# A change to a kernel

A Trainium2 kernel in raw Bass. Each change is traced through the code before it is run; then its result is given, and at the end why.

## The inputs

From the reference program:

~~~python
D_MODEL = 1024
BATCH = 1
SEQ = 256
DEPTH = 1
N_HEADS = 8
HEAD_DIM = 64
ATTN_WIDTH = N_HEADS * HEAD_DIM
ROPE_THETA = 10000.0
MOBA_BLOCK = 256
MOBA_TOPK = 3
Q_CHUNK = 64
SSM_GROUP_SIZE = 16
SSM_GROUPS = 32
SSM_WIDTH = SSM_GROUPS * SSM_GROUP_SIZE
SSM_STATE = 64
DT_MIN = 0.001
DT_MAX = 0.1
IN_WIDTH = SSM_WIDTH + 3 * ATTN_WIDTH + 2 * D_MODEL
N_EXPERTS = 32
TOP_K = 4
D_FF = D_MODEL
SWIGLU_ALPHA = 1.702
SWIGLU_LIMIT = 7.0
MOE_BLOCK = 128
NORM_EPS = 1e-6
NEG_INF = -1e30
DEPTH_2 = 2
NEG_INF_2 = -1e30
TINY = 1e-30
D_FF_2 = 2816
Q_BLOCK = 128
MLA_HEADS = 8
MLA_NOPE = 64
MLA_ROPE = 32
MLA_V = 64
MLA_Q_LORA = 256
MLA_KV_LORA = 128
GLA_HEADS = 4
GLA_DK = 64
GLA_DV = 128
GLA_GATE_RANK = 16
GLA_GATE_TAU = 16.0
GLA_CHUNK = 64
NSA_HEADS = 16
NSA_KV_GROUPS = 4
NSA_HEAD_DIM = 64
NSA_CMP_LEN = 32
NSA_CMP_STRIDE = 16
NSA_CMP_HIDDEN = 128
NSA_SEL_LEN = 64
NSA_TOP_N = 16
NSA_WINDOW = 512
NSA_Q_BLOCK = 64
NSA_FORCE_SCORE = 1e4
HY_IN = sum(HY_SPLITS)
def setup_inputs(seed=0):
    out = dict(first_inputs(seed))
    for name, value in second_inputs(seed + 1).items():
        if name != "x":
            out[name + "_2"] = value
    return out
def setup_inputs(seed=0):
    import zlib
    import numpy as np
    out = dict(_drawn_inputs(seed))
    spreads = {}
    factors = {'ffn_post_g': 3.179,
     'ssm_lam_re': 200.0,
     'b_gate': 8.0,
     'b_up': 8.0,
     'b_down': 8.0,
     'ffn_norm_2': 3.745,
     'mix_norm_2': 3.271,
     'mla_q_norm_2': 8.0,
     'mla_kv_norm_2': 8.0,
     'gla_b_a_2': 3.35,
     'gla_out_norm_2': 7.688,
     'nsa_pos_k_2': 21.42,
     'final_norm_2': 22.846,
     'nsa_pos_v_2': 23.142,
     'ssm_c_re': 4.657}
    for name, (base, spread) in spreads.items():
        noise = np.random.default_rng([zlib.crc32(name.encode()), seed]).standard_normal(out[name].shape)
        drawn = base * np.exp(spread * noise) if base else spread * noise
        out[name] = jnp.asarray(drawn.astype(out[name].dtype))
    for name, factor in factors.items():
        out[name] = (out[name] * factor).astype(out[name].dtype)
    return out
~~~

## The kernel

This version passes the check below. Parts that the changes do not touch are left out, as marked.

~~~python
from contextlib import ExitStack
import numpy as np
import concourse.bass as bass
from concourse import mybir
F32 = mybir.dt.float32
F32R = mybir.dt.float32r
BF16 = mybir.dt.bfloat16
I32 = mybir.dt.int32
ALU = mybir.AluOpType
ACT = mybir.ActivationFunctionType
AX_X = mybir.AxisListType.X
P = 128
S = 256
TT = S // P
D = 1024
KT = D // P
# ... lines 17 to 19 left out
E = 32
# ... lines 21 to 23 left out
STEP_COLS = 256
# ... lines 25 to 32 left out
MOE_RING = 9
# ... lines 34 to 41 left out
FFN_STEPS = DFF2 // STEP_COLS
# ... lines 43 to 49 left out
HEADS, HD = 8, 64
# ... lines 51 to 55 left out
NSA_H, NSA_G = 16, 4
CMP_LEN, CMP_STRIDE, CMP_HID = 32, 16, 128
N_CMP = (S - CMP_LEN) // CMP_STRIDE + 1
SLOT = STEP_WIDTH
# ... lines 60 to 78 left out
    at, out = 0, {}
# ... lines 80 to 83 left out
PARAM_AT, PARAM_W = offsets(PARAMS)
CONST_AT, CONST_W = offsets(CONSTS)
ANGLE_AT, ANGLE_W = offsets([(n, w) for n, _, _, w in ANGLES])
# ... lines 87 to 89 left out
HYA = Q_LORA + KV_LORA + MLA_ROPE + GLA_RANK
# ... lines 91 to 116 left out
    def wait(self, at=None):
        self.engine.wait_ge(self.sem, self.n if at is None else at)
NSA_ORDER = (2, 0, 1, 3, 4)
class Item:
    def __init__(self, src, width, slot, free, landed):
        self.src, self.width, self.slot, self.free, self.landed = src, width, slot, free, landed
class Part:
    def __init__(self, src, lo, width, slot, at, free, sem, landed):
        self.src, self.lo, self.width, self.slot, self.at, self.free, self.sem, self.landed = src, lo, width, slot, at, free, sem, landed
# ... lines 126 to 129 left out
def plan_ring(sig):
    freed = [None] * 3
    landed = [0] * 3
    plan, order = {}, []
    turn = 0
    def item(name, src, width, done, slot=None):
        nonlocal turn
        if slot is None:
            slot = turn % 3
            turn += 1
        landed[slot] += 16
        plan[name] = Item(src, width, slot, freed[slot], landed[slot])
        order.append(plan[name])
        freed[slot] = done
# ... lines 144 to 155 left out
        plan[name] = Part(src, lo, width, slot, 2048 * sub, held[slot, sub], sems[slot, sub], count[slot, sub])
# ... lines 157 to 161 left out
        g, kt = divmod(i, KT)
# ... lines 163 to 168 left out
    for slot in (0, 2):
        landed[slot] = count[slot, 0]
# ... lines 171 to 175 left out
    landed[0], freed[0] = count[0, 0], (sig["merge_ready"], 3)
    turn = 1
# ... lines 178 to 181 left out
    before = list(order)
    freed = [(sig["moe_gu"], len(MOE_PLAN[0].events))] * 3
    order.clear()
    turn = 0
    def ffn(q):
        base = FFN_STEPS * q
# ... lines 188 to 190 left out
    for j in range(4):
        item(f"hy{j}", ("hy_in", j), HYA * KT if j == 0 else 4096, (sig["proj_ready"], 8 + 2 * j + 2))
        if j == 1:
            item("lora", ("lora", 0), 2 * 768 + 1024, (sig["lora_ready"], 8))
    for j in range(2):
# ... lines 196 to 207 stand in the diff
    lo, hi = PARAM_AT[name]
    return k["params"][:, lo + (a or 0):(lo + b if b is not None else hi)]
def con(k, name, a=None, b=None):
    lo, hi = CONST_AT[name]
    return k["consts"][:, lo + (a or 0):(lo + b if b is not None else hi)]
# ... lines 213 to 216 left out
def cond_scalar(k, act):
    s = k["sig"]
    act.wait_ge(s["cond_loaded"], 16)
    act.activation(k["cond"][:, 0:KT], k["cond"][:, 2 * KT:3 * KT], ACT.Sigmoid).then_inc(s["cond_sig"], 1)
# ... lines 221 to 235 left out
    g, part = divmod(j, 3)
    it = k["plan"][f"ada{j}"]
    bank = k["ps"][(4, 0, 1)[g]]
    pe.wait_ge(k["landed"][it.slot], it.landed)
    for kk, kt in enumerate(ADA_PARTS[part]):
# ... lines 241 to 246 left out
    g, kt = divmod(i, KT)
    it = k["plan"][f"step{i}"]
# ... lines 249 to 251 left out
        at = it.at + c * 512
        mm = pe.matmul(bank[32 * c:32 * c + 32, :], k["cond"][:, KT + kt:KT + kt + 1].to_broadcast([P, 32]), k["ring"][it.slot][:, at:at + 512], start=kt == 0, stop=kt == KT - 1)
    mm.then_inc(s["ada_ready"], 1)
def ada_vector(k, dve, g):
    s, vs = k["sig"], k["vs"]
    if g == 0:
        it, at = k["plan"]["ada2"], 2 * ADA_GROUP
    else:
        it = k["plan"][f"tail{g}"]
        at = it.at
        dve.wait_ge(it.sem, it.landed)
    r, bank = k["ada_r"][:, g, :], k["ps"][(4, 0, 1)[g]]
    bias, gain = (k["ring"][it.slot][:, at + i * 512:at + (i + 1) * 512] for i in range(2))
# ... lines 265 to 268 left out
    if plus:
        lo, hi = plus
        vs.mark(dve.scalar_tensor_tensor(out=r[lo:hi, :], in0=r[lo:hi, :], scalar=1.0, in1=gain[lo:hi, :], op0=ALU.add, op1=ALU.mult))
    if times:
        lo, hi = times
# ... lines 274 to 280 left out
        mm = pe.matmul(k["ps"][6][:, 4 * c:4 * c + 4], k["ada_r"][:, 0, c * P:(c + 1) * P], con(k, "ident")[:, 0:P:32], start=True, stop=True)
# ... lines 282 to 287 left out
    at = 4 * (kt % 4) + kt // 4
# ... lines 289 to 303 left out
    at = (2 + 2 * g) * D + c * 512
    act.wait_ge(s["wide_ready"], i + 1)
    act.activation(k["rows"][:, at:at + 512], k["ps"][wide_bank(i)][:, :], ACT.Copy).then_inc(s["wide_read"], 1)
def angles_vector(k, dve):
# ... lines 308 to 311 left out
    ang, turns, tmp = k["rope"][:, 0, :], k["rope"][:, 1, :], k["rope"][:, 2, :]
    for name, col, freq, w in ANGLES:
        lo, hi = ANGLE_AT[name]
# ... lines 315 to 324 left out
    for part in (PI_HI, PI_MID, PI_LO):
# ... lines 326 to 341 left out
def norm_stats_scalar(k, act, i):
    s = k["sig"]
    for t in range(TT):
        act.wait_ge(s["x_ready"], 2 * i + t + 1)
        act.activation(k["xn"][:, t, :], k["x"][:, t, :], ACT.Square, accum_out=k["ss"][:, t:t + 1]).then_inc(s["sumsq"], 1)
    act.wait_ge(s["meansq"], i + 1)
# ... lines 348 to 358 stand in the diff
    s, vs = k["sig"], k["vs"]
    dve.wait_ge(s["sumsq"], 2 * i + 2)
    dve.tensor_scalar(k["ss"][:, 2:4], k["ss"][:, 0:2], 1.0 / D, EPS, ALU.mult, ALU.add).then_inc(s["meansq"], 1)
    dve.wait_ge(s["root"], i + 1)
    if squared:
        vs.mark(dve.reciprocal(k["ss"][:, 4:6], k["ss"][:, 2:4]))
        vs.wait()
# ... lines 366 to 380 stand in the diff
    for b in range(2):
        act.wait_ge(s["xT_ready"], b + 1)
        for kk in range(2):
# ... lines 384 to 386 left out
        ins.then_inc(s["hT_act"], 1)
def first_norm_vector(k, dve):
    s = k["sig"]
    dve.wait_ge(s["gcol_done"], 1)
    for b in range(2, 4):
        dve.wait_ge(s["xT_ready"], b + 1)
        for kk in range(2):
            kt = 2 * b + kk
            gain, shift = modulation(k, kt)
            ins = dve.tensor_scalar(k["hT"][:, kt, :], k["ps"][b][:, kk * S:(kk + 1) * S], gain, shift, ALU.mult, ALU.add)
        ins.then_inc(s["hT_dve"], 1)
# ... lines 398 to 404 stand in the diff
        act.wait_ge(s["xT_ready"], 4 * i + b + 1)
        for kk in range(2):
            kt = 2 * b + kk
            ins = act.activation(k["hT_hi"][:, kt, :], turn_bank(k, b, i)[:, kk * S:(kk + 1) * S], ACT.Copy, scale=gain[:, kt:kt + 1])
    ins.then_inc(s["hT_act"], 1)
def ffn_norm_vector(k, dve, i, gain, half):
    s = k["sig"]
    dve.wait_ge(s["hT_act"], 2 * i + half + 1)
    for b in range(2 * half, 2 * half + 2):
        for kk in range(2):
            kt = 2 * b + kk
            ins = dve.scalar_tensor_tensor(out=k["hT_lo"][:, kt, :], in0=turn_bank(k, b, i)[:, kk * S:(kk + 1) * S], scalar=gain[:, kt:kt + 1],
                                           in1=k["hT_hi"][:, kt, :].bitcast(F32), op0=ALU.mult, op1=ALU.subtract)
    ins.then_inc(s["hT_dve"], 1)
def norm_rows_vector(k, dve, i):
    s = k["sig"]
    vs = k["vs"]
    dve.wait_ge(s["sumsq"], 2 * i + 2)
    dve.tensor_scalar(k["ss"][:, 2:4], k["ss"][:, 0:2], 1.0 / D, EPS, ALU.mult, ALU.add).then_inc(s["meansq"], 1)
    dve.wait_ge(s["root"], i + 1)
    vs.mark(dve.reciprocal(k["ss"][:, 4:6], k["ss"][:, 2:4]))
# ... lines 426 to 440 stand in the diff
    for b in range(2 * half, 2 * half + 2):
        for kk in range(2):
            for t in range(TT):
                kt = 2 * b + kk
                mm = pe.transpose(turn_bank(k, b, i)[:, (kk * 2 + t) * P:(kk * 2 + t + 1) * P], k["x"][:, t, kt * P:(kt + 1) * P], con(k, "ident"))
        mm.then_inc(s["xT_ready"], 1)
def norm_turn_tensor(k, pe, i):
    s = k["sig"]
    pe.wait_ge(s["xn_ready"], 2 * i + 2)
    for b in range(4):
        for kk in range(2):
            for t in range(TT):
# ... lines 453 to 481 stand in the diff
        dst = dsts[j]
        u = base + 2 * j + t
        eng.wait_ge(s["proj_ready"], u + 1)
        d = dst[:, t, :]
        bank = k["ps"][banks[u % len(banks)]][:, 0:d.shape[1]]
        if norm is not None:
            eng.wait_ge(s["xn_ready"], 2 * norm + 2)
        scale = k["ss"][:, 4 + t:5 + t] if norm is not None else 1.0
        if t == 0:
            eng.activation(d, bank, ACT.Copy, scale=scale).then_inc(s["proj_act"], 1)
        elif norm is not None:
            eng.tensor_scalar(d, bank, scale, None, ALU.mult).then_inc(s["proj_dve"], 1)
        else:
            eng.tensor_copy(d, bank).then_inc(s["proj_dve"], 1)
def rows_read_scalar(k, act, dsts, j):
    s = k["sig"]
    for t, done in enumerate((s["proj_act"], s["proj_dve"])):
        act.wait_ge(s["proj_ready"], 2 + 2 * j + t + 1)
        act.activation(dsts[j][:, t, :], k["ps"][2 + t][:, :], ACT.Copy).then_inc(done, 1)
class Entry:
    def __init__(self, names, ncols, base, norm, at, rooms, ready):
        self.names, self.ncols, self.base, self.norm, self.at, self.rooms, self.ready = names, ncols, base, norm, at, rooms, ready
# ... lines 504 to 511 left out
def in_weights_high(k, act, e, j, half):
    s = k["sig"]
    it = k["plan"][e.names[j]]
    act.wait_ge(k["landed"][it.slot], it.landed)
    for sem, at in e.ready(k, j, half):
        act.wait_ge(sem, at)
    act.activation(in_high(k, e, j, half), in_plain(k, e, j, half), ACT.Copy).then_inc(s["in_w_hi"], 1)
def in_weights_low(k, dve, e, j, half):
    s = k["sig"]
    dve.wait_ge(s["in_w_hi"], e.at + 2 * j + half + 1)
    low_part(dve, in_low(k, e, j, half), in_plain(k, e, j, half), in_high(k, e, j, half)).then_inc(s["in_w_lo"], 1)
def in_products_tensor(k, pe, e, j, t, half):
    s = k["sig"]
    n, u = e.ncols[j], e.base + 2 * j + t
    pe.wait_ge(s["in_w_hi"], e.at + 2 * j + half + 1)
    pe.wait_ge(s["in_w_lo"], e.at + 2 * j + half + 1)
    if half == 0 and j >= 2:
        pe.wait_ge(s["proj_act"] if t == 0 else s["proj_dve"], (u - 4) // 2 + 1)
    if j == 0 and t == 0:
        pe.wait_ge(s["hT_act"], 2 * e.norm + half + 1)
        pe.wait_ge(s["hT_dve"], 2 * e.norm + half + 1)
    for kk in range(4):
        kt = 4 * half + kk
        h = [k[part][:, kt, t * P:(t + 1) * P] for part in ("hT_hi", "hT_lo")]
        w = [part(k, e, j, half)[:, kk * n:(kk + 1) * n] for part in (in_high, in_low)]
        mm = split_product(pe, k["ps"][u % 4][:, 0:n], h, w, kt == 0, kt == KT - 1)
    if half == 1:
        mm.then_inc(s["proj_ready"], 1)
def in_first_tensor(k, pe, e):
    s = k["sig"]
    n = e.ncols[0]
    pe.wait_ge(s["in_w_hi"], e.at + 1)
    pe.wait_ge(s["hT_act"], 2 * e.norm + 1)
    def term(h, w):
        for kt in range(4):
            for t in range(TT):
                pe.matmul(k["ps"][(e.base + t) % 4][:, 0:n], k[h][:, kt, t * P:(t + 1) * P], w(k, e, 0, 0)[:, kt * n:(kt + 1) * n], start=h == "hT_hi" and w is in_high and kt == 0, stop=False)
    term("hT_hi", in_high)
    stream_turn_tensor(k, pe, e.norm, 1)
    pe.wait_ge(s["in_w_lo"], e.at + 1)
    term("hT_hi", in_low)
    pe.wait_ge(s["hT_dve"], 2 * e.norm + 1)
    term("hT_lo", in_high)
def u_tensor(k, pe, b):
    s = k["sig"]
    it = k["plan"]["w_u"]
# ... lines 558 to 560 left out
        for kt in range(KT):
# ... lines 562 to 564 left out
def rope_rotate(eng, steps, dst, src, nh, half, cos, sin, tmp):
    p = cos.shape[0]
    a, b, c, d = (tmp[0:p, i, 0:nh * half].rearrange("p (h x) -> p h x", h=nh) for i in range(4))
    cb, sb = spread(cos, nh), spread(sin, nh)
    lo, hi = src[:, :, 0:half], src[:, :, half:2 * half]
    steps.mark(eng.tensor_tensor(a, lo, cb, ALU.mult))
    steps.mark(eng.tensor_tensor(b, hi, sb, ALU.mult))
    steps.mark(eng.tensor_tensor(c, hi, cb, ALU.mult))
    steps.mark(eng.tensor_tensor(d, lo, sb, ALU.mult))
    steps.wait()
    steps.mark(eng.tensor_tensor(dst[:, :, 0:half], a, b, ALU.subtract))
    steps.mark(eng.tensor_tensor(dst[:, :, half:2 * half], c, d, ALU.add))
    steps.wait()
def angle(k, table, name, p=P):
    lo, hi = ANGLE_AT[name]
# ... lines 580 to 605 left out
def ssm_mix_vector(k, dve):
# ... lines 607 to 638 left out
    plus, minus, neg_im, tmp = ssm_mixed(k)
# ... lines 640 to 643 left out
def ssm_mix_ends_vector(k, dve):
    vs = k["vs"]
    plus, minus, neg_im, tmp = ssm_mixed(k)
# ... lines 647 to 707 left out
    at = 4096 + 1024 * (i % 2)
# ... lines 709 to 765 left out
    lo = PARAM_AT["d_skip"][0]
# ... lines 767 to 770 left out
    it = k["plan"]["ssm_b"]
# ... lines 772 to 791 left out
        for n_, (c, trig, part) in enumerate(((0, 0, 0), (1, 1, 1), (2, 0, 1), (2, 1, 0))):
# ... lines 793 to 797 left out
        j, at = divmod(m, 2 * KT)
        half, t, kt = at // KT, at // 4 % 2, at // KT * 4 + at % 4
        it = k["plan"][f"qkv{2 * j + half}"]
# ... lines 801 to 805 left out
        lo = it.at + (kt % 4) * 512
        mm = pe.matmul(k["ps"][2 + u % 2][:, :], k["hT"][:, kt, t * P:(t + 1) * P], k["ring"][it.slot][:, lo:lo + 512], start=kt == 0, stop=kt == KT - 1)
# ... lines 808 to 825 left out
    it = k["plan"]["w_glu"]
# ... lines 827 to 863 left out
        for src, n, col in pieces:
# ... lines 865 to 874 left out
        src = k["ps"][b % 4][0:n, 0:cols]
# ... lines 876 to 882 left out
    for src, n, col in pieces:
        p = src.shape[0]
        mm = pe.transpose(k["ps"][bank][0:n, col:col + p], src, con(k, "ident")[0:p, 0:p])
# ... lines 886 to 889 left out
    src = k["ps"][bank][0:n, 0:cols]
    eng.wait_ge(s["heads_T"], ready)
    if scalar:
        eng.activation(dst, src, ACT.Copy, scale=gain[0] if gain else 1.0).then_inc(s["heads_T_act"], 1)
# ... lines 894 to 903 left out
        u.n, u.pair, u.banks = first_batch + n, pair, 2 * ((first_banks + n) % 3)
# ... lines 905 to 914 left out
    mask, ident = k["mask_b"][:, 0, :], k["mask_b"][:, 1, :]
    def masks(u, banks):
        ends = [[banks[side][:, lo + keys - P:lo + keys] for side in range(2)] for lo, keys in ((0, P), (P, S))]
# ... lines 918 to 931 left out
        banks = [k["ps"][u.banks + side] for side in range(2)]
        for lo, keys, t in ((0, P, 0), (P, S, 1)):
# ... lines 934 to 953 left out
        end = u.last and u.cmp is None
# ... lines 955 to 976 left out
        if after is not None and n in after:
# ... lines 978 to 985 left out
        banks = k["banks"][:, u.banks:u.banks + 2, :]
# ... lines 987 to 1013 left out
        if fill is not None and n in fill:
# ... lines 1015 to 1074 left out
        g, at = h // (NSA_H // NSA_G), 3 * h
# ... lines 1076 to 1085 left out
MERGE_SPLITS = ["hT", 0, 1, "ys", 2, 3, "ya", *range(4, 12), *(f"out{i}" for i in range(4))]
# ... lines 1087 to 1092 left out
    lo = merge_columns(p)
    return k["ring"][k["plan"][merge_item(p)].slot][:, lo:lo + 2048]
def merge_low(k, p):
    slot, lo = k["plan"][merge_item(p)].slot, merge_columns(p)
# ... lines 1097 to 1104 left out
        it = k["plan"][f"merge0_{p}"]
        act.wait_ge(it.sem, it.landed)
    else:
        it = k["plan"][merge_item(p)]
# ... lines 1109 to 1148 left out
    hi, lo = merge_high(k, p), merge_low(k, p)
    for kk in range(4):
        kt = 4 * (r % 2) + kk if r < 2 else kk
# ... lines 1152 to 1170 left out
    for kk in range(4):
# ... lines 1172 to 1177 left out
        ("turn", 0): lambda: first_gate_tensor(k, pe, 0, "m_hi", False),
# ... lines 1179 to 1185 left out
        for kk in range(2):
# ... lines 1187 to 1194 left out
        for kk in range(2):
# ... lines 1196 to 1201 left out
        for kk in range(2):
# ... lines 1203 to 1235 left out
    hi, lo = merge_high(k, f"out{2 * half + c}"), merge_low(k, f"out{2 * half + c}")
    for kk in range(4):
        w = [part[:, kk * 512:(kk + 1) * 512] for part in (hi, lo)]
        h = [cat_part(k, part, 4 * c + kk)[:, t * P:(t + 1) * P] for part in range(2)]
        mm = split_product(pe, k["ps"][4 + 2 * half + t][:, :], h, w, c == 0 and kk == 0, c == 1 and kk == 3)
# ... lines 1241 to 1254 left out
    for half in range(2):
# ... lines 1256 to 1305 left out
        self.names, self.at, self.kts, self.base = names, at, kts, base
# ... lines 1307 to 1312 left out
def out_high(k, c, half, kt, n=1):
    if half == 0:
        slot = k["plan"][c.names[kt // 4]].slot
# ... lines 1316 to 1319 left out
def out_plain(k, c, half, kt, n=1):
    return k["ring"][k["plan"][c.names[half]].slot][:, kt * 512:(kt + n) * 512]
def out_low(k, c, half, kt, n=1):
    return k["rests"][k["plan"][c.names[half]].slot][:, kt * 512:(kt + n) * 512]
def out_weights_high(k, act, c, half, chunks=slice(0, 4)):
    s = k["sig"]
    for name in c.names:
        it = k["plan"][name]
# ... lines 1328 to 1330 left out
def out_weights_low(k, dve, c, half, chunks=slice(0, 4)):
# ... lines 1332 to 1338 left out
    for kt in kts:
# ... lines 1340 to 1370 left out
        half, t = divmod(u, 2)
# ... lines 1372 to 1378 left out
        half, t = divmod(u, 2)
        dve.wait_ge(done, u + 1)
        g = k["rows"][:, row * D + half * 512:row * D + (half + 1) * 512]
        vs.mark(dve.tensor_tensor(k["xn"][:, t, half * 512:(half + 1) * 512], src(half, t), g, ALU.mult))
# ... lines 1383 to 1385 left out
    vs.mark(dve.tensor_tensor(k["ss"][:, 0:2], k["ss4"][:, :, 0], k["ss4"][:, :, 1], ALU.add))
# ... lines 1387 to 1741 left out
def split_product(pe, out, left, right, start, stop):
    pe.matmul(out, left[0], right[0], start=start, stop=False)
    pe.matmul(out, left[0], right[1], start=False, stop=False)
    return pe.matmul(out, left[1], right[0], start=False, stop=stop)
def low_part(dve, lo, x, hi):
    return dve.tensor_tensor(lo, x, hi.bitcast(F32), ALU.subtract)
# ... lines 1748 to 1812 left out
def moe_tensor(k, pe, sweep, part="whole"):
# ... lines 1814 to 1880 left out
    def bring_back(u, t):
# ... lines 1882 to 1885 left out
        base = moe_back(plan, u, t)
# ... lines 1887 to 1932 left out
def moe_add_vector(k, dve, plan, u, t, done):
    s = k["sig"]
    v = 2 * u.n + t
    base = moe_back(plan, u, t)
# ... lines 1937 to 2018 left out
def moe_scalar(k, act, sweep, part="whole", ends=False):
# ... lines 2020 to 2022 left out
    def gathered(g):
        q = max(g - 1, 0)
        lo, hi = gather_columns(g)
# ... lines 2026 to 2080 left out
def moe_sync(k, sp, sweep):
    s = k["sig"]
    e = {}
    for n in range(len(MOE_AHEAD), len(MOE_STREAM)):
# ... lines 2085 to 2099 left out
        if n == MOE_TAIL[0]:
# ... lines 2101 to 2103 left out
            for lo in (0, half):
                for c, m in enumerate(MOE_TAIL):
                    landed = k["moe_landed"][m % MOE_RING] if lo else s["late_loaded"]
                    sp.dma_start(k["pieces"][m % MOE_RING][:, lo:lo + half], k["src"]["moe"][bass.ds(MOE_PIECES * e[p] + 4 + c, 1), :, lo:lo + half].rearrange("o p n -> (o p) n")).then_inc(landed, 16)
            continue
        if n == MOE_TAIL[1]:
# ... lines 2110 to 2116 stand in the diff
def ffn_acts(k, part, m):
    return k[part if m < FFN_LAST else part.replace("act", "last")][:, :, :]
def down_free(q, m):
    return downs_at(q, 0 if m == FFN_LAST else m)
def ffn_tensor(k, pe, q, nxt=None):
    s = k["sig"]
    base = FFN_STEPS * q
    half_kt = KT // 2
    def first_half():
        i = FFN_NORM[q]
        pe.wait_ge(s["hT_act"], 2 * i + 1)
        if base >= 1:
            pe.wait_ge(s["act_ready"], base)
# ... lines 2130 to 2136 left out
        pe.wait_ge(s["ffn_w_lo"], 2 * base + 1)
        term("hT_hi", "ffn_lo")
        pe.wait_ge(s["hT_dve"], 2 * i + 1)
        term("hT_lo", "ffn_hi").then_inc(s["gu_ready"], 1)
# ... lines 2141 to 2160 left out
    def turn(m):
# ... lines 2162 to 2202 left out
def downs_at(q, m):
    return 2 + (FFN_STEPS + 3) * q + m
# ... lines 2205 to 2210 left out
def ffn_vector(k, dve, q, gain):
    s, vs = k["sig"], k["vs"]
    base = FFN_STEPS * q
    def weights_low(m, piece):
        ffn_weights_low(k, dve, q, m, piece)
    def swiglu(m):
        n = base + m
        banks = [k["ps"][2 * (n % 2) + t] for t in range(TT)]
# ... lines 2219 to 2255 left out
def ffn_add_vector(k, dve, q, u):
    s = k["sig"]
    t, half = quarters(q < 3)[u]
    dve.wait_ge(s["down_done"], downs_at(q, FFN_STEPS - 1) + u + 1)
    x = k["x"][:, t, half * 512:(half + 1) * 512]
    dve.scalar_tensor_tensor(out=x, in0=k["ps"][4 + 2 * half + t][:, :], scalar=0.5, in1=x, op0=ALU.mult, op1=ALU.add).then_inc(s["x_ready"], 1)
# ... lines 2262 to 2271 left out
def ffn_scalar(k, act, q, gain, following=None):
    s = k["sig"]
    base = FFN_STEPS * q
    def weights_high(m, piece):
        ffn_weights_high(k, act, q, m, piece)
    def sigmoid(m):
        n = base + m
        act.wait_ge(s["gu_ready"], 2 * n + 2)
        for t in range(TT):
            ins = act.activation(k["sg"][:, t * STEP_COLS:(t + 1) * STEP_COLS], k["ps"][2 * (n % 2) + t][:, 0:STEP_COLS], ACT.Sigmoid, scale=k["ss"][:, 4 + t:5 + t])
        ins.then_inc(s["sig_ready"], 1)
    def turned_high(m):
        n = base + m
        act.wait_ge(s["actT_ready"], n + 1)
        act.wait_ge(s["down_done"], down_free(q, m))
        act.activation(ffn_acts(k, "act_hi", m).rearrange("p a b -> p (a b)"), k["ps"][2 * (n % 2)][:, :], ACT.Copy).then_inc(s["actT_hi"], 1)
    i = FFN_NORM[q]
    ffn_norm_scalar(k, act, i, gain, 0)
    if q == 0:
        weights_high(0, 1)
    ffn_norm_scalar(k, act, i, gain, 1)
    weights_high(1, 0)
    stream_squares_scalar(k, act, i)
    act.wait_ge(s["xn_ready"], 2 * i + 2)
    sigmoid(0)
    weights_high(1, 1)
    for m in range(FFN_STEPS):
        if m < FFN_LAST:
            weights_high(m, 2)
        turned_high(m)
        if m + 1 < FFN_LAST:
            weights_high(m + 2, 0)
            sigmoid(m + 1)
            weights_high(m + 2, 1)
        elif m + 1 == FFN_LAST:
            weights_high(m + 1, 2)
            if q == 1:
                ffn_weights_high(k, act, 2, 0, 0)
            sigmoid(m + 1)
            if q == 1:
                ffn_weights_high(k, act, 2, 0, 1)
            if following is not None:
                following()
# ... lines 2315 to 2360 left out
HY_BASE = 8
# ... lines 2362 to 2444 left out
def mla_rows(k, eng, steps, t, done, tmp):
# ... lines 2446 to 2448 left out
    cos, sin = angle(k, k["cos"], f"m{t}"), angle(k, k["sin"], f"m{t}")
# ... lines 2450 to 2619 left out
def gla_squares_scalar(k, act):
    s = k["sig"]
    act.wait_ge(s["gla_o"], 2)
    for t in range(TT):
        for h in range(GLA_H):
            act.activation(k["rsig2"][:, t, h * P:(h + 1) * P], gla_rows(k, t, h), ACT.Square,
                           accum_out=k["small"][:, 16 + 4 * t + h:17 + 4 * t + h]).then_inc(s["small_sq"], 1)
# ... lines 2627 to 2632 left out
def mla_turn_tensor(k, pe, j):
    s = k["sig"]
    if j < 2:
        pe.wait_ge(s["rows_dve"], 3)
        pe.wait_ge(s["rows_pool"], 1)
        pe.wait_ge(s["proj_act"] if j == 0 else s["proj_dve"], HY_BASE // 2 + 3)
    elif j < 6:
        mla_turned(k, pe, j - 2)
    else:
        pe.wait_ge(s["proj_act"] if j == 6 else s["proj_dve"], HY_BASE // 2 + 4)
# ... lines 2643 to 2653 left out
def gla_turned_scalar(k, act):
    s = k["sig"]
    for b in range(2):
        act.wait_ge(s["heads_T"], HY_T + 15 + b)
        act.activation(gla_turn_jobs(k)[1][b][0], k["ps"][b][:, :], ACT.Copy).then_inc(s["heads_T_act"], 1)
def gla_turned_vector(k, dve):
    s = k["sig"]
    for b in range(2):
        dve.wait_ge(s["heads_T_act"], HY_HALF + 7 + b + 1)
        hi, lo = gla_turn_jobs(k)[1][b]
        low_part(dve, lo, k["ps"][b][:, :], hi).then_inc(s["heads_T_dve"], 1)
# ... lines 2665 to 2679 stand in the diff
    kd = k["kd"][:, t, w, :, :, :]
    rows = (k["nkv"], k["nwv"])[w]
    rope_rotate(eng, steps, kd[:, :, 0, :], rows[:, t, 0:NSA_G * HD].rearrange("p (h x) -> p h x", h=NSA_G), NSA_G, HD // 2, cos, sin, tmp)
    steps.mark(eng.tensor_copy(kd[:, :, 1, :], kd[:, :, 0, :]))
    steps.wait()
# ... lines 2685 to 2689 left out
def nsa_turn_jobs(k):
    jobs, reads = [], []
    def four(tile, dst, tiles, *gain):
        for b in range(tiles // 2):
# ... lines 2694 to 2711 stand in the diff
    w = k["ring"][k["plan"]["nsa_c"].slot]
    pe.wait_ge(s["cmp_blk"], 8)
# ... lines 2714 to 2719 left out
def cmp_heads_tensor(k, pe):
    s = k["sig"]
# ... lines 2722 to 2728 stand in the diff
    pe.wait_ge(s["cmp_hid"], 2)
    for h in range(0, NSA_H, 2):
        quad, g = 32 * (h // 2 % 4), h // (NSA_H // NSA_G)
        mm = pe.matmul(k["ps"][7][quad:quad + 32, h // 8 * HD:(h // 8 + 1) * HD], k["hid_v"][:, g, :, :].rearrange("p a b -> p (a b)"), w[:, at + HD:at + 2 * HD], start=True, stop=True)
    mm.then_inc(s["cmp_kv"], 1)
# ... lines 2734 to 2801 left out
def cmp_weights_vector(k, dve):
# ... lines 2803 to 2820 left out
    vs.wait()
    vs.mark(dve.tensor_scalar(k["cs"][:, :, :], k["cs"][:, :, :], TINY, None, ALU.max))
# ... lines 2823 to 2829 stand in the diff
        dve.tensor_tensor(k["cp"][:, t, :, 0:N_CMP], k["cp"][:, t, :, 0:N_CMP], spread_last(k["cs"][:, t, :], N_CMP), ALU.mult).then_inc(s["cmp_p"], 1)
def cmp_shares_vector(k, dve):
# ... lines 2832 to 2842 stand in the diff
    act.wait_ge(s["cmp_h"], 1)
    for c in range(2):
        act.activation(k["hidT"][:, c, :], k["ps"][4 + c][:, 0:NSA_G * N_CMP], ACT.Sigmoid).then_inc(s["cmp_sig"], 1)
# ... lines 2846 to 2850 left out
def program(nc, src, out):
    ctx = ExitStack()
    with ctx:
        def sem(name):
            return ctx.enter_context(nc.semaphore(name))
        k = {"src": src}
        k["sig"] = {n: sem(n) for n in SIGNALS}
        k["landed"] = [sem(f"landed{i}") for i in range(3)]
# ... lines 2859 to 2861 left out
        k["banks"] = ctx.enter_context(nc.psum_tensor("bank", [P, 8, 512], F32))
        k["ps"] = [k["banks"][:, i, :] for i in range(8)]
        def place(stack, name, shape, dt=F32):
            t = stack.enter_context(nc.sbuf_tensor(name, shape, dt))
            k[name] = t
            return t
# ... lines 2868 to 2877 left out
        ring = [place(ctx, f"slot{i}", [P, SLOT]) for i in range(3)]
# ... lines 2879 to 2887 left out
        a.close()
        a = ExitStack()
# ... lines 2890 to 2895 stand in the diff
        a = ExitStack()
        place(a, "work_first", [P, 2048])
# ... lines 2898 to 2944 left out
        mix = ExitStack()
# ... lines 2946 to 3018 left out
        ffn = ExitStack()
# ... lines 3020 to 3023 left out
        place(ffn, "act_hi", [P, STEP_TILES, S], F32R)
        k["final_row"] = work[:, 512:1536]
        ffn.close()
# ... lines 3027 to 3033 stand in the diff
        second["cat_lo"] = k["hT_r"]
        place2(hy, second, "mk", [P, TT, 768])
        a = ExitStack()
# ... lines 3037 to 3057 left out
        second["rsig"], second["rsig2"] = k["xn"][:, :, 0:512], k["xn"][:, :, 512:1024]
        hy.close()
# ... lines 3060 to 3069 stand in the diff
            place2(a, third, name, shape)
        a.close()
        a = ExitStack()
# ... lines 3073 to 3085 left out
        moba, mla, nsa = moba_batches(f), mla_batches(second), nsa_batches(third)
# ... lines 3087 to 3091 left out
        def _(sp):
# ... lines 3093 to 3130 left out
        def _(act):
# ... lines 3132 to 3217 left out
            out_weights_high(second, act, HY_OUT, 1)
            act.wait_ge(s["out_ready"], 5)
# ... lines 3220 to 3236 stand in the diff
            out_weights_high(third, act, NSA_OUT, 0)
            nsa_turn_read(third, act, 8, 0)
            attend_scalar(third, act, nsa)
            out_weights_high(third, act, NSA_OUT, 1)
            act.wait_ge(s["out_ready"], 9)
# ... lines 3242 to 3247 left out
        def _(dve):
# ... lines 3249 to 3325 left out
            dve.wait_ge(s["xn_ready"], 2 * HY_IN.norm + 2)
# ... lines 3327 to 3342 left out
            ffn_vector(k, dve, 1, gain["ffn", 1])
            for u in range(3):
                ffn_add_vector(k, dve, 1, u)
# ... lines 3346 to 3367 stand in the diff
            cmp_weights_vector(third, dve)
            nsa_turn_read(third, dve, 7, 4)
# ... lines 3370 to 3372 left out
            dve.wait_ge(s["proj_dve"], NSA_BASE // 2 + 5)
# ... lines 3374 to 3387 left out
        def _(pe):
# ... lines 3389 to 3462 left out
                          after={2: lambda: gla_turn_tensor(second, pe), 3: first_products})
            out_rest_tensor(second, pe, HY_OUT, 2, 4)
# ... lines 3465 to 3471 stand in the diff
            for j in range(2):
# ... lines 3473 to 3478 stand in the diff
            cmp_heads_tensor(third, pe)
            nsa_project_tensor(third, pe, 3, 0)
# ... lines 3481 to 3483 left out
            turn_one(third, pe, turns[3], 4)
            nsa_turned(third, pe, 2)
# ... lines 3486 to 3494 stand in the diff
            nsa_project_tensor(third, pe, 4, 0)
            pe.wait_ge(s["rows_pool"], 3)
# ... lines 3497 to 3515 left out
        def _(pool):
# ... lines 3517 to 3579 left out
def layout(a):
# ... lines 3581 to 3607 left out
    ends = np.zeros(P, p2.dtype)
# ... lines 3609 to 3644 left out
    ns = w["nsa_w_in_2"]
# ... lines 3646 to 3654 left out
def kernel(**inputs):
# ... lines 3656 to 3659 left out
    src = {n: nc.dram_tensor(f"in_{n}", v.shape, mybir.dt.from_np(v.dtype), kind="ExternalInput").ap() for n, v in arrays.items()}
# ... lines 3661 to 3664 left out
~~~

## The check

Each version is built for the chip and then run in the instruction-level simulator with its race detector on. The run must end, and the outputs must be finite and agree with the reference within bounds. A version can fail by a data race, a semaphore race, a deadlock, NaN or inf, wrong values, a read of memory that it has not written, or a refusal by the build. The simulator fills memory that was never written with NaN and refuses most reads of bytes that still belong to an earlier tile.

## Change 1, to the kernel above

~~~diff
--- before.py
+++ after.py
@@ -196,12 +196,13 @@
         item(f"hy_out{j}", ("hy_out", j), 4096, (sig["out_ready"], 4 + 2 * j + 2))
     ffn(1)
     ffn(2)
+    even, odd, small = (turn % 3, (turn + 1) % 3, (turn + 2) % 3)
     for at, j in enumerate(NSA_ORDER):
-        item(f"nsa{j}", ("nsa_in", j), 4096, (sig["proj_ready"], 16 + 2 * at + 2))
+        item(f"nsa{j}", ("nsa_in", j), 4096, (sig["proj_ready"], 16 + 2 * at + 2), slot=(even, odd)[at % 2])
         if at == 1:
-            item("nsa_c", ("nsa_c", 0), 4096 + 384 + 128, (sig["cmp_kv"], 2))
+            item("nsa_c", ("nsa_c", 0), 4096 + 384 + 128, (sig["cmp_kv"], 2), slot=small)
     for j in range(2):
-        item(f"nsa_out{j}", ("nsa_out", j), 4096, (sig["out_ready"], 8 + 2 * j + 2))
+        item(f"nsa_out{j}", ("nsa_out", j), 4096, (sig["out_ready"], 8 + 2 * j + 2), slot=(odd, small)[j])
     ffn(3)
     return plan, before, order
 def par(k, name, a=None, b=None):
@@ -348,11 +349,11 @@
     act.activation(k["ss"][:, 2:4], k["ss"][:, 2:4], ACT.Sqrt).then_inc(s["root"], 1)
 def stream_at(i):
     return 4 + 4 * (i - 2)
-def stream_squares_scalar(k, act, i):
+def stream_squares_scalar(k, act, i, spare=None):
     s = k["sig"]
     for t in range(TT):
         act.wait_ge(s["x_ready"], stream_at(i) + 3 + t)
-        act.activation(k["xn"][:, t, :], k["x"][:, t, :], ACT.Square, accum_out=k["ss"][:, t:t + 1]).then_inc(s["sumsq"], 1)
+        act.activation(k["xn"][:, t, :] if spare is None else spare[:, t, :], k["x"][:, t, :], ACT.Square, accum_out=k["ss"][:, t:t + 1]).then_inc(s["sumsq"], 1)
     act.wait_ge(s["meansq"], i + 1)
     act.activation(k["ss"][:, 2:4], k["ss"][:, 2:4], ACT.Sqrt).then_inc(s["root"], 1)
 def token_scale_vector(k, dve, i, squared=False):
@@ -366,15 +367,6 @@
         dve.tensor_tensor(k["ss"][:, 6:8], k["ss"][:, 4:6], k["ss"][:, 4:6], ALU.mult).then_inc(s["xn_ready"], 2)
     else:
         dve.reciprocal(k["ss"][:, 4:6], k["ss"][:, 2:4]).then_inc(s["xn_ready"], 2)
-def mixer_norm_scalar(k, act, i, gain):
-    s = k["sig"]
-    for b in range(2):
-        act.wait_ge(s["xT_ready"], 4 * i + b + 1)
-        for kk in range(2):
-            kt = 2 * b + kk
-            ins = act.activation(k["hT"][:, kt, :], turn_bank(k, b, i)[:, kk * S:(kk + 1) * S], ACT.Copy, scale=gain[:, kt:kt + 1])
-        ins.then_inc(s["hT_act"], 1)
-    stream_squares_scalar(k, act, i)
 def first_norm_scalar(k, act):
     s = k["sig"]
     act.wait_ge(s["gcol_done"], 1)
@@ -398,7 +390,7 @@
 def quarters(by_half):
     return [(t, half) for half in range(2) for t in range(TT)] if by_half else [(t, half) for t in range(TT) for half in range(2)]
 def turn_bank(k, b, i):
-    return k["ps"][4 + b - 2 if b >= 2 else (0 if i == 6 else 2 - FIRST_BANK[i]) + b]
+    return k["ps"][4 + b - 2 if b >= 2 else 2 - FIRST_BANK[i] + b]
 def ffn_norm_scalar(k, act, i, gain, half):
     s = k["sig"]
     for b in range(2 * half, 2 * half + 2):
@@ -426,15 +418,6 @@
     vs.wait()
     for t in range(TT):
         dve.tensor_scalar(k["xn"][:, t, :], k["x"][:, t, :], k["ss"][:, 4 + t:5 + t], None, ALU.mult).then_inc(s["xn_ready"], 1)
-def mixer_norm_vector(k, dve, i, gain):
-    s = k["sig"]
-    for b in range(2, 4):
-        dve.wait_ge(s["xT_ready"], 4 * i + b + 1)
-        for kk in range(2):
-            kt = 2 * b + kk
-            ins = dve.tensor_scalar(k["hT"][:, kt, :], turn_bank(k, b, i)[:, kk * S:(kk + 1) * S], gain[:, kt:kt + 1], None, ALU.mult)
-        ins.then_inc(s["hT_dve"], 1)
-    token_scale_vector(k, dve, i)
 def stream_turn_tensor(k, pe, i, half):
     s = k["sig"]
     pe.wait_ge(s["x_ready"], stream_at(i) + 2 * half + 2)
@@ -453,29 +436,6 @@
                 kt = 2 * b + kk
                 mm = pe.transpose(k["ps"][b][:, (kk * 2 + t) * P:(kk * 2 + t + 1) * P], k["xn"][:, t, kt * P:(kt + 1) * P], con(k, "ident"))
         mm.then_inc(s["xT_ready"], 1)
-def project_tensor(k, pe, names, base, ncols, src, kts, start, part=None, banks=(0, 1, 2, 3), norm=None):
-    s = k["sig"]
-    steps = list(part or range(2 * kts * len(names)))
-    if norm is not None:
-        steps[:2 * KT] = [t * KT + kt for half in range(2) for t in range(TT) for kt in range(half * KT // 2, (half + 1) * KT // 2)]
-    for at, m in enumerate(steps):
-        (j, t), kt = divmod(m // kts, 2), m % kts
-        it = k["plan"][names[j]]
-        n = ncols[j]
-        u = base + 2 * j + t
-        if kt == 0:
-            pe.wait_ge(k["landed"][it.slot], it.landed)
-            if u - len(banks) >= start:
-                pe.wait_ge(s["proj_act"] if t == 0 else s["proj_dve"], (u - len(banks)) // 2 + 1)
-        if norm is not None and at == 0:
-            pe.wait_ge(s["hT_act"], 2 * norm + 2)
-        if norm is not None and at == 2:
-            stream_turn_tensor(k, pe, norm, 1)
-        if norm is not None and at == KT:
-            pe.wait_ge(s["hT_dve"], 2 * norm + 2)
-        mm = pe.matmul(k["ps"][banks[u % len(banks)]][:, 0:n], src[:, kt, t * P:(t + 1) * P], k["ring"][it.slot][:, kt * n:(kt + 1) * n], start=kt == 0, stop=kt == kts - 1)
-        if kt == kts - 1:
-            mm.then_inc(s["proj_ready"], 1)
 def project_read(k, eng, t, base, dsts, part=None, banks=(0, 1, 2, 3), norm=None):
     s = k["sig"]
     for j in part or range(len(dsts)):
@@ -2110,7 +2070,7 @@
             continue
         sp.dma_start(k["pieces"][slot][:, :], k["src"]["moe"][bass.ds(MOE_PIECES * e[p] + j, 1), :, :].rearrange("o p n -> (o p) n")).then_inc(k["moe_landed"][slot], 16)
 FFN_NORM = (2, 4, 5, 7)
-FIRST_BANK = {3: 0, **{i: 2 * (FFN_STEPS * q % 2) for q, i in enumerate(FFN_NORM)}}
+FIRST_BANK = {3: 0, 6: 0, **{i: 2 * (FFN_STEPS * q % 2) for q, i in enumerate(FFN_NORM)}}
 FFN_LAST = FFN_STEPS - 1
 def ffn_room(m, piece):
     return 3 if piece == 2 and m == FFN_LAST else piece
@@ -2665,15 +2625,27 @@
 NSA_BASE = 16
 NSA_T = 24
 NSA_HALF = 15
-def nsa_project_tensor(k, pe, j, t, lo=0, hi=KT):
-    at = (2 * j + t) * KT
-    project_tensor(k, pe, [f"nsa{i}" for i in NSA_ORDER], NSA_BASE, [512] * 5, k["hT"], KT, NSA_BASE, part=range(at + lo, at + hi))
+def nsa_rooms(k, j, half):
+    if half == 0:
+        return k["ends"][k["plan"][NSA_IN.names[j]].slot]
+    return k["in_room"][:, :] if j % 2 else k["cat_hi"][:, :, :].rearrange("p a b -> p (a b)")
+def nsa_rooms_free(k, j, half):
+    s = k["sig"]
+    if j >= 2:
+        return [(s["proj_ready"], NSA_BASE + 2 * (j - 2) + 2)]
+    if half == 1:
+        return [(s["down_done"], downs_at(2, FFN_LAST) + (4 if j else 0))]
+    return []
+NSA_IN = Entry([f"nsa{j}" for j in NSA_ORDER], [512] * 5, NSA_BASE, 6, HY_IN.at + 2 * len(HY_IN.names), nsa_rooms, nsa_rooms_free)
+def nsa_project_tensor(k, pe, j, t, halves=(0, 1)):
+    for half in halves:
+        in_products_tensor(k, pe, NSA_IN, j, t, half)
 def nsa_read(k, eng, t, j):
     project_read(k, eng, t, NSA_BASE, [k["kcv"], k["nq"][:, :, 0:512], k["nq"][:, :, 512:1024], k["nkv"], k["nwv"]], part=(j,), norm=6)
 def nsa_query_rows(k, eng, steps, t, done, tmp):
     cos, sin = angle(k, k["cos"], f"b{t}"), angle(k, k["sin"], f"b{t}")
-    rope_rotate(eng, steps, k["xn"][:, t, :].rearrange("p (h x) -> p h x", h=NSA_H), k["nq"][:, t, :].rearrange("p (h x) -> p h x", h=NSA_H),
-                NSA_H, HD // 2, cos, sin, tmp)
+    q = k["nq"][:, t, :].rearrange("p (h x) -> p h x", h=NSA_H)
+    rope_rotate(eng, steps, q, q, NSA_H, HD // 2, cos, sin, tmp)
     eng.drain().then_inc(done, 1)
 def nsa_key_rows(k, eng, steps, t, w, done, tmp):
     cos, sin = angle(k, k["cos"], f"b{t}"), angle(k, k["sin"], f"b{t}")
@@ -2694,18 +2666,39 @@
             jobs.append([(tile(2 * b + c, t), P, (2 * c + t) * P) for c in range(2) for t in range(TT)])
             reads.append((dst[:, 2 * b:2 * b + 2, :].rearrange("p a b -> p (a b)"), P, 2 * S, *gain))
     four(lambda c, t: k["kcv"][:, t, c * P:(c + 1) * P], k["kcvT"], 4)
-    four(lambda c, t: k["xn"][:, t, c * P:(c + 1) * P], k["nqT"], 8, HD ** -0.5)
+    four(lambda c, t: k["nq"][:, t, c * P:(c + 1) * P], k["nqT"], 8, HD ** -0.5)
     four(lambda c, t: k["kd"][:, t, 0, c, :, :].rearrange("p a b -> p (a b)"), k["ksT"], 4)
     four(lambda c, t: k["kd"][:, t, 1, c, :, :].rearrange("p a b -> p (a b)"), k["kwT"], 4)
     return jobs, reads
+def gate_part(k, name):
+    end = k["ends"][k["plan"]["nsa_c"].slot]
+    at = {"plain": 0, "hi": 1024, "lo": 1536}[name]
+    return end[:, at:at + KT * 3 * NSA_H]
+def gates_high(k, act):
+    s = k["sig"]
+    it = k["plan"]["nsa_c"]
+    act.wait_ge(k["landed"][it.slot], it.landed)
+    act.activation(gate_part(k, "hi"), gate_part(k, "plain").bitcast(F32), ACT.Copy).then_inc(s["gate_sig"], 1)
+def gates_low(k, dve):
+    s = k["sig"]
+    dve.wait_ge(s["gate_sig"], 1)
+    low_part(dve, gate_part(k, "lo"), gate_part(k, "plain").bitcast(F32), gate_part(k, "hi")).then_inc(s["gate_in"], 1)
 def gates_tensor(k, pe):
     s = k["sig"]
-    it = k["plan"]["nsa_c"]
-    w = k["ring"][it.slot]
-    pe.wait_ge(k["landed"][it.slot], it.landed)
+    n = 3 * NSA_H
+    pe.wait_ge(s["gate_sig"], 1)
+    pe.wait_ge(s["gate_in"], 1)
+    for kt in range(KT):
+        w = [gate_part(k, part)[:, kt * n:(kt + 1) * n] for part in ("hi", "lo")]
+        h = [k[part][:, kt, :] for part in ("hT_hi", "hT_lo")]
+        mm = split_product(pe, k["ps"][6][0:n, 0:S], w, h, kt == 0, kt == KT - 1)
+    mm.then_inc(s["gate_in"], 1)
+def gates_turn_tensor(k, pe):
+    s = k["sig"]
+    n = 3 * NSA_H
+    pe.wait_ge(s["gate_sig"], 2)
     for t in range(TT):
-        for kt in range(KT):
-            mm = pe.matmul(k["ps"][6][:, t * 48:(t + 1) * 48], k["hT"][:, kt, t * P:(t + 1) * P], w[:, 4096 + kt * 48:4096 + (kt + 1) * 48], start=kt == 0, stop=kt == KT - 1)
+        mm = pe.transpose(k["ps"][7][:, t * n:(t + 1) * n], k["kcr"][0:n, t * P:(t + 1) * P], con(k, "ident")[0:n, 0:n])
     mm.then_inc(s["gate_in"], 1)
 def cmp_blocks_tensor(k, pe):
     s = k["sig"]
@@ -2722,7 +2715,7 @@
     w = k["ring"][k["plan"]["nsa_c"].slot]
     at = 4096 + 384
     pe.wait_ge(s["cmp_hid"], 1)
-    pe.wait_ge(s["gate_sig"], 1)
+    pe.wait_ge(s["gate_sig"], 3)
     for g in range(NSA_G):
         mm = pe.matmul(k["ps"][6][0:N_CMP, g * HD:(g + 1) * HD], k["hidT"][:, 0, g * N_CMP:(g + 1) * N_CMP], w[:, at:at + HD], start=True, stop=True)
     mm.then_inc(s["cmp_kv"], 1)
@@ -2823,7 +2816,7 @@
     vs.wait()
     vs.mark(dve.reciprocal(k["cs"][:, :, :], k["cs"][:, :, :]))
     vs.wait()
-    dve.wait_ge(s["gate_sig"], 1)
+    dve.wait_ge(s["gate_sig"], 3)
     vs.mark(dve.tensor_tensor(k["cs"][:, :, :], k["cs"][:, :, :], k["gates"][:, :, 0:48:3], ALU.mult))
     vs.wait()
     for t in range(TT):
@@ -2832,11 +2825,15 @@
     s = k["sig"]
     dve.wait_ge(s["cmp_pT"], 1)
     dve.tensor_copy(k["cpT"][:, :, :].rearrange("p a b -> p (a b)"), k["ps"][7][:, :]).then_inc(s["cmp_kT_read"], 1)
+def gates_copy_scalar(k, act):
+    s = k["sig"]
+    act.wait_ge(s["gate_in"], 2)
+    act.activation(k["kcr"][0:3 * NSA_H, :], k["ps"][6][0:3 * NSA_H, 0:S], ACT.Copy).then_inc(s["gate_sig"], 1)
 def gates_scalar(k, act):
     s = k["sig"]
-    act.wait_ge(s["gate_in"], 1)
+    act.wait_ge(s["gate_in"], 3)
     for t in range(TT):
-        ins = act.activation(k["gates"][:, t, :], k["ps"][6][:, 48 * t:48 * (t + 1)], ACT.Sigmoid, scale=k["ss"][:, 4 + t:5 + t])
+        ins = act.activation(k["gates"][:, t, :], k["ps"][7][:, 48 * t:48 * (t + 1)], ACT.Sigmoid, scale=k["ss"][:, 4 + t:5 + t])
     ins.then_inc(s["gate_sig"], 1)
 def cmp_hidden_scalar(k, act):
     s = k["sig"]
@@ -2890,6 +2887,9 @@
         place(a, "hT_r", [P, KT, S], F32R)
         a.close()
         place(ctx, "hT", [P, KT, S])
+        a = ExitStack()
+        place(a, "xn_lo", [P, KT, S], F32R)
+        a.close()
         place(ctx, "xn", [P, TT, D])
         place(ctx, "consts", [P, CONST_W])
         place(ctx, "params", [P, PARAM_W])
@@ -3027,7 +3027,7 @@
         hy = ExitStack()
         second = dict(k)
         def place2(stack, target, name, shape):
-            target[name] = stack.enter_context(nc.sbuf_tensor(f"{name}_{'h' if target is second else 'n'}", shape, F32R if name in ("cat_hi", "hT_lo") else F32))
+            target[name] = stack.enter_context(nc.sbuf_tensor(f"{name}_{'h' if target is second else 'n'}", shape, F32R if name in ("cat_hi", "hT_lo", "in_room") else F32))
         for name, shape in (("hya", [P, TT, HYA]), ("hyb", [P, TT, 512]), ("hyv", [P, TT, 512]), ("hyr", [P, TT, 512]), ("beside", [P, 2 * PIECE - TT * (HYA + 3 * 512)]), ("cat_hi", [P, KT, S]), ("lora_n", [P, TT, 384]),
                             ("loraT", [P, 3, S]), ("mq", [P, TT, 768]), ("mkv", [P, TT, 1024]), ("tmp_pool", [P, 4, 128])):
             place2(hy, second, name, shape)
@@ -3060,10 +3060,16 @@
         third = dict(k)
         ns = ExitStack()
         for name, shape in (("nq", [P, TT, 1024]), ("kcv", [P, TT, 512]), ("nkv", [P, TT, 512]), ("cat_hi", [P, KT, S]), ("nwv", [P, TT, 512]), ("kd", [P, TT, 2, NSA_G, 2, HD]),
-                            ("tmp_pool", [P, 4, 512]), ("nqT", [P, 8, S]), ("ksT", [P, 4, S]), ("kwT", [P, 4, S]), ("gates", [P, TT, 48]),
+                            ("tmp_pool", [P, 4, 512]), ("nqT", [P, 8, S])):
+            place2(ns, third, name, shape)
+        a = ExitStack()
+        place2(a, third, "in_room", [P, 2048])
+        a.close()
+        for name, shape in (("ksT", [P, 4, S]), ("kwT", [P, 4, S]), ("gates", [P, TT, 48]),
                             ("vcmp", [P, 2, 2 * HD]), ("cp", [P, TT, NSA_H, 16]), ("cpT", [P, 2, S]), ("cs", [P, TT, NSA_H])):
             place2(ns, third, name, shape)
-        third["cat_lo"] = k["hT_r"]
+        third["cat_lo"] = third["hT_hi"] = k["hT_r"]
+        third["hT_lo"] = k["xn_lo"]
         a = ExitStack()
         for name, shape in (("kcvT", [P, 4, S]), ("blk", [P, CMP_LEN, NSA_G, N_CMP]), ("hidT", [P, 2, NSA_G * N_CMP]), ("hid_v", [P, NSA_G, 2, 16]), ("kcr", [P, S]), ("kcmp", [P, NSA_G, 2, HD]),
                             ("kcmpT", [P, NSA_G, 2, N_CMP])):
@@ -3220,17 +3226,30 @@
             ffn_weights_high(k, act, 1, 0, 0)
             ffn_weights_high(k, act, 1, 0, 1)
             ffn_scalar(k, act, 1, gain["ffn", 1])
-            ffn_scalar(k, act, 2, gain["ffn", 2])
-            mixer_norm_scalar(k, act, 6, gain["mix", 1])
+            ffn_scalar(k, act, 2, gain["ffn", 2], lambda: in_weights_high(third, act, NSA_IN, 0, 0))
+            for half in range(2):
+                ffn_norm_scalar(third, act, 6, gain["mix", 1], half)
+            in_weights_high(third, act, NSA_IN, 0, 1)
+            in_weights_high(third, act, NSA_IN, 1, 0)
+            stream_squares_scalar(k, act, 6, third["nq"])
+            in_weights_high(third, act, NSA_IN, 1, 1)
+            gates_high(third, act)
             nsa_read(third, act, 0, 0)
             nsa_read(third, act, 0, 1)
             nsa_turn_read(third, act, 0, 4)
+            in_weights_high(third, act, NSA_IN, 2, 0)
+            gates_copy_scalar(third, act)
+            in_weights_high(third, act, NSA_IN, 2, 1)
             gates_scalar(third, act)
             nsa_read(third, act, 0, 2)
+            in_weights_high(third, act, NSA_IN, 3, 0)
+            in_weights_high(third, act, NSA_IN, 3, 1)
             cmp_hidden_scalar(third, act)
             nsa_read(third, act, 0, 3)
+            in_weights_high(third, act, NSA_IN, 4, 0)
             nsa_turn_read(third, act, 2, 5)
             nsa_turn_read(third, act, 4, 5)
+            in_weights_high(third, act, NSA_IN, 4, 1)
             cmp_exp_scalar(third, act)
             nsa_read(third, act, 0, 4)
             nsa_turn_read(third, act, 6, 5)
@@ -3346,22 +3365,36 @@
             ffn_norm_vector(k, dve, 5, gain["ffn", 2], 0)
             ffn_add_vector(k, dve, 1, 3)
             ffn_vector(k, dve, 2, gain["ffn", 2])
-            for u in range(4):
+            in_weights_low(third, dve, NSA_IN, 0, 0)
+            for u in range(3):
                 ffn_add_vector(k, dve, 2, u)
-            mixer_norm_vector(k, dve, 6, gain["mix", 1])
+            ffn_norm_vector(third, dve, 6, gain["mix", 1], 0)
+            ffn_add_vector(k, dve, 2, 3)
+            ffn_norm_vector(third, dve, 6, gain["mix", 1], 1)
+            in_weights_low(third, dve, NSA_IN, 0, 1)
+            in_weights_low(third, dve, NSA_IN, 1, 0)
+            token_scale_vector(k, dve, 6)
+            in_weights_low(third, dve, NSA_IN, 1, 1)
             nsa_read(third, dve, 1, 0)
+            gates_low(third, dve)
             cmp_clear_vector(third, dve)
             nsa_turn_read(third, dve, 1, 5)
             cmp_blocks_vector(third, dve)
+            in_weights_low(third, dve, NSA_IN, 2, 0)
             nsa_read(third, dve, 1, 1)
+            in_weights_low(third, dve, NSA_IN, 2, 1)
+            in_weights_low(third, dve, NSA_IN, 3, 0)
             cmp_hidden_vector(third, dve)
+            in_weights_low(third, dve, NSA_IN, 3, 1)
             nsa_read(third, dve, 1, 2)
             dve.wait_ge(s["proj_dve"], NSA_BASE // 2 + 3)
             nsa_query_rows(third, dve, k["vs"], 1, s["rows_dve"], k["tmp_dve"])
             cmp_heads_vector(third, dve)
             nsa_turn_read(third, dve, 3, 4)
+            in_weights_low(third, dve, NSA_IN, 4, 0)
             nsa_turn_read(third, dve, 5, 4)
             cmp_turn_vector(third, dve)
+            in_weights_low(third, dve, NSA_IN, 4, 1)
             nsa_read(third, dve, 1, 3)
             dve.wait_ge(s["proj_dve"], NSA_BASE // 2 + 4)
             nsa_key_rows(third, dve, k["vs"], 1, 0, s["rows_dve"], k["tmp_dve"])
@@ -3465,7 +3498,9 @@
             ffn_tensor(k, pe, 1, nxt=5)
             ffn_tensor(k, pe, 2, nxt=6)
             turns = nsa_turn_jobs(third)[0]
-            project_tensor(third, pe, [f"nsa{j}" for j in NSA_ORDER], NSA_BASE, [512] * 5, k["hT"], KT, NSA_BASE, part=range(2 * KT), norm=6)
+            in_first_tensor(third, pe, NSA_IN)
+            for t in range(TT):
+                nsa_project_tensor(third, pe, 0, t, (1,))
             nsa_project_tensor(third, pe, 1, 0)
             pe.wait_ge(s["proj_act"], NSA_BASE // 2 + 1)
             pe.wait_ge(s["proj_dve"], NSA_BASE // 2 + 1)
@@ -3473,6 +3508,7 @@
                 turn_one(third, pe, turns[j], 4 + j)
             gates_tensor(third, pe)
             nsa_project_tensor(third, pe, 1, 1)
+            gates_turn_tensor(third, pe)
             nsa_project_tensor(third, pe, 2, 0)
             cmp_blocks_tensor(third, pe)
             nsa_project_tensor(third, pe, 2, 1)
@@ -3486,9 +3522,9 @@
             turn_one(third, pe, turns[4], 5)
             nsa_turned(third, pe, 3)
             turn_one(third, pe, turns[5], 4)
-            nsa_project_tensor(third, pe, 3, 1, 0, 4)
+            nsa_project_tensor(third, pe, 3, 1, (0,))
             cmp_turn_tensor(third, pe)
-            nsa_project_tensor(third, pe, 3, 1, 4, 8)
+            nsa_project_tensor(third, pe, 3, 1, (1,))
             nsa_turned(third, pe, 4)
             nsa_turned(third, pe, 5)
             cmp_score_tensor(third, pe)
~~~

### Trace

1. The hunks in order.
- `plan_ring`: `nsa{j}` alternate `even`/`odd`; `nsa_c` goes to `small`; `nsa_out0` to `odd`, `nsa_out1` to `small`; `turn` no longer advances.
- `stream_squares_scalar`: optional `spare` target.
- `mixer_norm_scalar`, `mixer_norm_vector`, `project_tensor` removed.
- `turn_bank` and `FIRST_BANK[6] = 0`: norm 6 turns into banks 2, 3, 4, 5.
- `NSA_IN`, `nsa_rooms`, `nsa_rooms_free`: split projection via `in_w_hi`, `in_w_lo`; rooms `ends`, `cat_hi`, `in_room`.
- `nsa_query_rows` rotates `nq` in place; the turn job reads `nq`.
- Gates: split product to bank 6, copy to `kcr`, transpose to bank 7; `gate_sig` and `gate_in` count to 3.
- Placement: `xn_lo` over `xn`, `in_room` over `ksT`/`kwT`, `hT_hi` is `hT_r`.
- Act, DVE and PE programs reordered.

2. Ring slots. Call even E, odd O, small S. At 0..4 the slots are E, O, E, O, E; `nsa_c` is in S. Item at=2 is freed by `proj_ready` 18 (end of j=0), at=3 by 20, at=4 by 22. `nsa_out0` (O) waits for 24, `nsa_out1` (S) for `cmp_kv` 2. Before the change eight items advanced `turn` by 8, so the next slot was turn+2. Now `ffn(3)` would start at E if it uses `turn`, with `free` = `proj_ready` 26, which PE reaches without any later load. The body of `ffn` is left out.

3. Counts. `at = HY_IN.at + 2*len(names)`. Act issues `in_weights_high` as (0,0), (0,1), (1,0) … (4,1): ten increments, and DVE ten in the same order, so `e.at + 2j + half + 1` matches. `ffn_norm_scalar` gives one `hT_act` per half; `in_first_tensor` waits 13, and (j=0, t=0, half=1) waits 14. The removed pair also gave two each, so norm 7 is unchanged. `gate_sig`: high 1, copy 2, sigmoid 3, all on Act. `gate_in`: DVE 1, then PE 2 and 3, and PE increments only after `pe.wait_ge(s["gate_in"], 1)`. Each value has one source.

4. Projection banks. u = 16..25 uses bank u%4: j=0 takes 0, 1; j=1 takes 2, 3. Norm 6 turns lie in 2, 3 (half 0) and 4, 5. Does j=1, t=0 write bank 2 before it is read? PE has passed `hT_dve` 13 in `in_first_tensor`, which follows both readers. For j≥2, u=20 waits `proj_act` (16//2)+1 = 9, the read of u=16; u=25 waits `proj_dve` 11, the read of u=21 in bank 1. Banks 0 and 1 at the first term: `turned_high` of q=2, m=10 has n=32, bank 0, and precedes on Act the instruction that gives `hT_act` 13.

5. Banks 4, 5 for half 1. `stream_turn_tensor` waits `x_ready` stream_at(6)+4 = 24, all four `ffn_add_vector` reads. The later `turn_one(turns[j], 4+j)` comes after PE's wait on `hT_dve` 14. Both reuses are ordered.

6. `xn_lo` over `xn`. The squares now go to `nq`, so nothing in norm 6 writes `xn`. The previous writer, squares of norm 5 on Act, is covered by DVE's `sumsq` wait. The junk write of `nq` is followed on Act by the `meansq` wait, and `project_read` waits `xn_ready` 14. `xn` is next written in norm 7, long after PE's last read of `hT_lo` at u=25. `nq` shares the region of the FFN buffers; its write waits `x_ready` 23, 24, which follow `down_done`.

7. In-place rotation. The four products read `lo`, `hi` into `tmp`; `steps.wait()` stands before both writes to `dst`. The in-place form is ordered.

8. Rooms. Half 1 of j=0 writes `cat_hi` after `downs_at(2, FFN_LAST)` = 2+28+10 = 40; j=1 writes `in_room` after 44, the last down product. Which FFN buffer lies under `cat_hi` is left out. For j≥2 the wait `proj_ready` 16+2(j−2)+2 covers the last PE read of the same room. Does `in_room` (j=3) meet `ksT`? `ksT` reads are turn jobs 6, 7, whose source for t=1 needs the projection u=23 read, so PE has finished with the room. Does attention write `cat_hi` during j=4? It follows in PE order, through semaphores. `ends[slot]` for half 0: its definition is left out; j=0 has only the `landed` wait.

9. Gates, bank 6. `plain` is 0..384, `hi` 1024..1408, `lo` 1536..1920; the loaded width is 4608, so `ends` columns 0..512 hold loaded data if `ends` starts at 4096, and `hi`, `lo` are clear of it. The output is [48, 256] fp32, inside one bank, one `start`. Act's copy waits `gate_in` 2. `cmp_heads_tensor` rewrites bank 6 after `gate_sig` 3, which follows the copy. `kcr` is later written by `cmp_heads_vector` (body left out), downstream of `cmp_kv`, hence of `gate_sig` 3 and the transposes.

10. Bank 7. The transposes write columns 0..96 after `gate_sig` 2. Earlier readers are FFN adds, covered by `x_ready` 24. Act reads after `gate_in` 3; the value matmuls into bank 7 follow the `gate_sig` 3 wait. The transpose input [48, 128] with identity [48, 48] gives [128, 48], tokens on partitions, matching `scale=ss[:, 4+t]`.

11. Deadlock check, in program order. DVE `in_weights_low(0,0)` precedes the adds; it needs Act's `following()`, which needs `nsa2` landed in E, freed by an FFN event. That condition is left out; the same hook exists for the earlier entry. Act (0,1) needs 40, (1,0) needs O landed, squares need `meansq` 7 from `token_scale_vector`, which DVE reaches after low (1,0). Act (1,1) needs 44. `gates_high` needs `nsa_c` only. Act `nsa_read(0,1)` needs u=18, which needs low (1,1), issued before. PE then needs `proj_dve` 9 and `gates_low`, both next on DVE. Act high (2,0) needs 18; the gates copy needs PE's `gates_tensor`, and the sigmoid needs PE's u=19, which has its weights. Low (2,0), (2,1) precede DVE's low (3,0). Act reaches high (3,0) after `nsa_read(0,2)`, u=20, and O reloaded after 20. PE `cmp_blocks_tensor` and u=21 need nothing later. High (3,1) precedes `cmp_hidden_scalar`. High (4,0) needs E after 22; PE's u=24 comes after the score step. DVE low (4,0) stands before turn read 5; Act gives high (4,0) before turn read 2, needing only u=22. Low (4,1) needs Act past turn read 4 (`turns[4]`), which PE issues before `turns[5]`. No cycle appears.

12. Removed waits. `project_tensor` waited on `landed`; PE now inherits it through `in_w_hi`. `gates_tensor` lost its `nsa_c` wait, and `cmp_blocks_tensor` shows none, but `gate_sig` 1 follows Act's wait on it. Is `hT_hi` half 1 safe against FFN readers? All products of FFN 2, gate-up and down, precede the half-1 turns in PE order.

13. Space and operands. `xn_lo` (8 KiB) and `in_room` (8 KiB) are closed scopes over equal-sized successors; no growth. Split operands are float32r on both sides if `ends` is float32r, which `bitcast(F32)` suggests. The gate `plain` part is read only as F32.

14. Weighing. No printed line shows a fault. The riskiest new access is Act's write of `cat_hi`, closed by the wait on `down_done` at `downs_at(2, FFN_LAST)`; next comes the reuse of `xn` as `hT_lo`, closed by the `spare` argument. Residual doubt lies in unseen layout and a possible race there. The forecast is a pass.

Verdict before the run: it passes the check (chance of passing: 66 in 100).

### Result

The version read memory that it had not written, or went out of bounds.

~~~text
RuntimeError: Attempt to read data for sbuf tensor end0 (id: 13) accessed memory that's potentially conflicting with
  - slot0 (line 2862, 
~~~

## Why change 1 failed

Another version passed the same check. Against the failing version:

~~~diff
--- before.py
+++ after.py
@@ -2671,18 +2671,20 @@
     four(lambda c, t: k["kd"][:, t, 1, c, :, :].rearrange("p a b -> p (a b)"), k["kwT"], 4)
     return jobs, reads
 def gate_part(k, name):
-    end = k["ends"][k["plan"]["nsa_c"].slot]
-    at = {"plain": 0, "hi": 1024, "lo": 1536}[name]
-    return end[:, at:at + KT * 3 * NSA_H]
+    slot = k["plan"]["nsa_c"].slot
+    if name == "plain":
+        return k["ring"][slot][:, 4096:4096 + KT * 3 * NSA_H]
+    at = 1024 if name == "hi" else 1536
+    return k["ends"][slot][:, at:at + KT * 3 * NSA_H]
 def gates_high(k, act):
     s = k["sig"]
     it = k["plan"]["nsa_c"]
     act.wait_ge(k["landed"][it.slot], it.landed)
-    act.activation(gate_part(k, "hi"), gate_part(k, "plain").bitcast(F32), ACT.Copy).then_inc(s["gate_sig"], 1)
+    act.activation(gate_part(k, "hi"), gate_part(k, "plain"), ACT.Copy).then_inc(s["gate_sig"], 1)
 def gates_low(k, dve):
     s = k["sig"]
     dve.wait_ge(s["gate_sig"], 1)
-    low_part(dve, gate_part(k, "lo"), gate_part(k, "plain").bitcast(F32), gate_part(k, "hi")).then_inc(s["gate_in"], 1)
+    low_part(dve, gate_part(k, "lo"), gate_part(k, "plain"), gate_part(k, "hi")).then_inc(s["gate_in"], 1)
 def gates_tensor(k, pe):
     s = k["sig"]
     n = 3 * NSA_H
~~~

The fault is in `gate_part`: `"plain"` is taken from `k["ends"][slot]`, columns 0..384 (8 × 3 × 16). The message shows `end0` as a tensor of its own whose bytes overlap `slot0`. The gate weights arrive with item `nsa_c` in the ring slot; the removed code read them as `w[:, 4096 + kt * 48:...]` with `w = k["ring"][it.slot]`. No printed instruction writes those columns under `ends` after that load. The rule is the checker's, given under "The check": most reads are refused while the bytes still belong to an earlier tile; the message reports such a conflict between `end0` and `slot0`. The `landed` wait orders the read but does not change the owner. The message as printed is cut off and names no reading instruction; `gates_high` is likely, since `gates_low` waits for its `gate_sig` increment.

The repair returns `k["ring"][slot][:, 4096:4096 + KT * 3 * NSA_H]` for `"plain"`, the name the load wrote, and drops the `bitcast(F32)`. That removes the aliased read. `"hi"` and `"lo"` stay in `ends`, where `gates_high` and `gates_low` write them before any read.

If `ends` starts at ring column 4096, both forms address the same bytes and only the checker objects. That offset is not printed and the chip case is not run.

The trace in hindsight. Step 9 went wrong: "`ends` columns 0..512 hold loaded data if `ends` starts at 4096". It tested whether the addresses hold data and whether `hi` and `lo` stay clear of them; that arithmetic (384, 1024..1408, 1536..1920, 4608) recounts correctly. It assumed that a load into the slot counts as a write of `ends`, and never asked who writes those columns under that name.

The offset of `ends` is left out, but the change of name was printed. The removed `gates_tensor` read through `k["ring"][it.slot]`, and `cmp_heads_tensor` still reads `nsa_c` that way. The `bitcast(F32)` on `"plain"` suggested that `ends` is a tensor of another dtype than the ring. `"hi"` and `"lo"` each had a printed writer; `"plain"` had none.

Step 13, "The gate `plain` part is read only as F32", checked the dtype alone. Step 14's "No printed line shows a fault" was therefore false. The trace named no fault at all.

To carry over. When a change moves a read to a second tensor laid over the same SBUF bytes, find the instruction that writes those columns under that tensor's name before the first read. A semaphore wait on a load made under the other name does not satisfy the simulator.
